# A change to a kernel

A Trainium2 kernel in Tile for eight cores. Each change is traced through the code before it is run; then its result is given, and at the end why.

## The inputs

From the reference program:

~~~python
D_MODEL = 1024
BATCH = 1
SEQ = 256
DEPTH = 2
HEAD_DIM = 64
N_HEADS = D_MODEL // HEAD_DIM
H_DIL = (N_HEADS * 3) // 8
H_FOX = (N_HEADS - H_DIL) // 2
H_SB = N_HEADS - H_DIL - H_FOX
DIL_PATTERNS = ((128, 1), (512, 4), (2048, 16))
BLOCK = 128
D_FF = ((8 * D_MODEL // 3 + 127) // 128) * 128
N_EXPERTS = 8
TOP_K = 2
N_DENSE = (DEPTH + 1) // 2
N_MOE = DEPTH // 2
PROJ_OUT = 3 * D_MODEL + H_FOX
EPS = 1e-6
NEG = -1e30
kernel_name = "hybrid_dilated_fox_stickbreaking_moe_block"
_drawn_inputs = setup_float32
def setup_float32(seed: int = 0) -> dict:
    key = jax.random.key(0)
    ks = jax.random.split(key, 16)
    f32 = jnp.float32
    sd = D_MODEL ** -0.5
    sf = D_FF ** -0.5
    return {
        "x": jax.random.normal(ks[0], (BATCH, SEQ, D_MODEL), f32),
        "mix_norm": 1.0 + 0.05 * jax.random.normal(ks[1], (DEPTH, D_MODEL), f32),
        "w_in": sd * jax.random.normal(ks[2], (DEPTH, D_MODEL, PROJ_OUT), f32),
        "forget_bias": 1.0 + 0.5 * jax.random.normal(ks[3], (DEPTH, H_FOX), f32),
        "head_norm": 1.0 + 0.05 * jax.random.normal(ks[4], (DEPTH, D_MODEL), f32),
        "w_out": sd * jax.random.normal(ks[5], (DEPTH, D_MODEL, D_MODEL), f32),
        "ffn_norm": 1.0 + 0.05 * jax.random.normal(ks[6], (DEPTH, D_MODEL), f32),
        "dense_w_gate": sd * jax.random.normal(ks[7], (N_DENSE, D_MODEL, D_FF), f32),
        "dense_w_up": sd * jax.random.normal(ks[8], (N_DENSE, D_MODEL, D_FF), f32),
        "dense_w_down": sf * jax.random.normal(ks[9], (N_DENSE, D_FF, D_MODEL), f32),
        "router_w": sd * jax.random.normal(ks[10], (N_MOE, D_MODEL, N_EXPERTS), f32),
        "moe_w_gate": sd * jax.random.normal(ks[11], (N_MOE, N_EXPERTS, D_MODEL, D_FF), f32),
        "moe_w_up": sd * jax.random.normal(ks[12], (N_MOE, N_EXPERTS, D_MODEL, D_FF), f32),
        "moe_w_down": sf * jax.random.normal(ks[13], (N_MOE, N_EXPERTS, D_FF, D_MODEL), f32),
        "final_norm": 1.0 + 0.05 * jax.random.normal(ks[14], (D_MODEL,), f32),
    }
def setup_float32(seed=0):
    import zlib
    import numpy as np
    out = dict(_drawn_inputs(seed))
    spreads = {}
    factors = {}
    for name, (base, spread) in spreads.items():
        noise = np.random.default_rng([zlib.crc32(name.encode()), seed]).standard_normal(out[name].shape)
        drawn = base * np.exp(spread * noise) if base else spread * noise
        out[name] = __import__('jax').numpy.asarray(drawn.astype(out[name].dtype))
    for name, factor in factors.items():
        out[name] = (out[name] * factor).astype(out[name].dtype)
    return out
def setup_inputs():
    return {k: jnp.asarray(v).astype(jnp.bfloat16) for k, v in setup_float32(0).items()}
~~~

## The kernel

This version passes the check below. Parts that the changes do not touch are left out, as marked.

~~~python
import numpy as np
import ml_dtypes
import concourse.bass as bass
from concourse import mybir
BF = mybir.dt.bfloat16
F32 = mybir.dt.float32
FH = mybir.dt.float16
DI = mybir.DependencyInfo(mybir.DependencyClass.Sync, mybir.DependencyReason.DATA)
ACT = mybir.ActivationFunctionType
ALU = mybir.AluOpType
AX = mybir.AxisListType
CORES = ("core_a", "core_b", "hbm")
G8 = [list(range(8))]
EPS = 1e-6
NEG = -1e30
CAP = 128
NBLK = 22
SLOT_B = [8 + (c + 3) % 8 for c in range(8)]
def input_shard_spec():
    return {
        "w_out": (None, None, CORES),
        "dense_w_gate": (None, None, CORES),
        "dense_w_up": (None, None, CORES),
        "dense_w_down": (None, None, CORES),
        "moe_w_gate": (None, CORES, None, None),
        "moe_w_up": (None, CORES, None, None),
        "moe_w_down": (None, CORES, None, None),
    }
def _tables():
# ... lines 30 to 38 left out
    def bf(m):
        return m.astype(ml_dtypes.bfloat16)
    masks = np.zeros((8, 128, 640), ml_dtypes.bfloat16)
    cst = np.zeros((8, 128, 32), np.float32)
    for c in range(8):
        sb = 1.0 if c < 5 else 0.0
        a = dil if c < 6 else causal
        a = np.concatenate([a[:128, :128], a[128:, :128]], axis=1)
        hi = bf(a)
        masks[c, :, 0:128] = bf((strict if c < 5 else causal)[:128, :128])
        masks[c, :, 128:384] = hi
        masks[c, :, 384:640] = bf(np.where(a > -1e29, a - hi.astype(np.float32), 0.0))
        cst[c, :, 0] = np.log(np.expm1(2.0 ** (-8.0 * (c + 1) / 6))) if c < 6 else 0.0
        cst[c, :, 1] = -1e4 if c < 5 else 0.0
        cst[c, 64:, 2] = sb * EPS ** 0.5
        cst[c, :, 3] = 1.0 - sb
# ... lines 55 to 67 left out
class InOrder:
    def __init__(self, tc, eng):
        self._tc, self._eng = tc, eng
    def __getattr__(self, name):
        f = getattr(self._eng, name)
        def call(*a, **k):
            r = f(*a, **k)
            if hasattr(r, "ins"):
                self._tc.keep_in_program_order(r)
            return r
        return call
def kernel(tc, ins, outs):
    nc = tc.nc
    V, S, T, SP = (InOrder(tc, e) for e in (nc.vector, nc.scalar, nc.tensor, nc.sync))
    P = nc.gpsimd
# ... lines 83 to 86 left out
    pid = nc.sync.partition_id()
    x = ins["x"]
    w_in = ins["w_in"]
    with tc.sbuf_pool(name="wt", bufs=1) as W, tc.sbuf_pool(name="act", bufs=1) as A, \
            tc.sbuf_pool(name="tmp", bufs=2) as B, tc.psum_pool(name="ps", bufs=1) as PS:
        def bank(i, shape, dtype=F32, name=None):
            return PS.tile(shape, dtype, tag=f"bank{i}", name=name or f"bank{i}")
        def after(d, anchor):
            if anchor is not None:
                tc.add_manual_dep(d.ins, anchor.ins.name, DI, reason="pace")
            return d
        xin = A.tile([128, 2, 1024], BF, name="xin", tag="g0")
        cold = W.tile([128, 256], BF, name="cold")
        V.memset(cold[:], 0.0)
        pcold = bank(7, [128, 256])
        for _ in range(10):
            T.matmul(pcold[:], cold[:, 0:128], cold[:], start=True, stop=True)
        uu = W.tile([128, 640], BF, name="uu")
        S.dma_start(out=uu[:, 0:128], in_=uu_d[:, 0:128])
        S.dma_start(out=xin[:, 1, :], in_=x[0, 128:256, :])
        wf = [W.tile([128, 8, 5], BF, name=f"wf{l}") for l in range(2)]
        S.preload_act_table_set("natural_log_exp_and_others")
        SP.dma_start(out=xin[:, 0, :], in_=x[0, 0:128, :])
        ident, U0, U1 = uu[:, 0:128], uu[:, 128:384], uu[:, 128:256]
        iota1, blk = uu[:, 384:512], uu[:, 512:640]
# ... lines 112 to 115 left out
        for l in range(2):
            wqk = W.tile([128, 2, 8, 128], BF, name=f"wqk{l}", tag=f"wqk{l}")
            wq.append(wqk[:, 0])
            wk.append(wqk[:, 1])
            wv.append(W.tile([128, 8, 128], BF, name=f"wv{l}"))
            wo.append(W.tile([128, 8, 128], BF, name=f"wo{l}"))
        cst = W.tile([128, 32], F32, name="cst")
        masks = W.tile([128, 1152], BF, name="masks")
        gv8 = W.tile([8, 128], BF, name="gv8")
        hng = W.tile([128, 2], BF, name="hng")
        def win_loads(l):
            src = w_in[l].rearrange("(k p) e -> p k e", p=128)
            return [(dst[:, :, 64 * s_:64 * s_ + 64], src[:, :, bass.ds(off + j * 1024, 64)])
                    for j, dst in ((2, wv[l]), (1, wk[l]), (0, wq[l])) for s_, off in ((0, offA), (1, offB))]
        def load_wf(l, anchor=None):
            src = w_in[l].rearrange("(k p) e -> p k e", p=128)
            after(SP.dma_start(out=wf[l][:], in_=src[:, :, 3072:3077]), anchor)
        def load_wo(l, anchor=None):
            src = ins["w_out"][l].rearrange("(h i j) m -> (h i) (j m)", i=8, j=8)
            dst = wo[l].rearrange("p j m -> p (j m)")
            for p0, p1, r0 in ((0, 64, 0), (64, 104, 88), (104, 128, 64)):
                after(SP.dma_start(out=dst[p0:p1], in_=src[r0:r0 + p1 - p0]), anchor)
        SP.dma_start(out=gv8[:], in_=ins["mix_norm"][0].rearrange("(k p) -> k p", p=128))
        for n_, (o_, i_) in enumerate(win_loads(0)):
            SP.dma_start(out=o_, in_=i_)
            if n_ == 1:
                load_wf(0)
# ... lines 143 to 145 left out
        P.dma_start(out=cst[:], in_=cst_d[bass.ds(pidg, 1), :, :].rearrange("a p f -> (a p) f"))
        fb = W.tile([128, 2, 5], BF, name="fb")
        P.dma_start(out=fb[:], in_=ins["forget_bias"][:, :].partition_broadcast(128))
        msrc = masks_d[bass.ds(pid, 1), :, :].rearrange("a p f -> (a p) f")
        SP.dma_start(out=masks[:, 128:768], in_=msrc)
        SP.dma_start(out=uu[:, 128:256], in_=uu_d[:, 128:256])
        SP.dma_start(out=iota1, in_=uu_d[:, 256:384])
        gown = W.tile([128, 4], BF, name="gown")
        for l in range(2):
            P.dma_start(out=hng[0:64, l:l + 1], in_=ins["head_norm"][l, bass.ds(offAg, 64)].rearrange("(p o) -> p o", o=1))
            P.dma_start(out=hng[64:128, l:l + 1], in_=ins["head_norm"][l, bass.ds(offBg, 64)].rearrange("(p o) -> p o", o=1))
        for j, (nm, l) in enumerate((("mix_norm", 1), ("ffn_norm", 0), ("ffn_norm", 1))):
            P.dma_start(out=gown[:, j:j + 1], in_=ins[nm][l, bass.ds(pidg * 128, 128)].rearrange("(p o) -> p o", o=1))
        load_wo(0)
        wg0 = W.tile([128, 8, 352], BF, name="wg0", tag="wg0")
        wu0 = W.tile([128, 8, 352], BF, name="wu0", tag="wu0")
        wd0 = W.tile([128, 8, 3, 128], BF, name="wd0", tag="wd0")
        SP.dma_start(out=wg0[:], in_=ins["dense_w_gate"][0].rearrange("(k p) f -> p k f", p=128))
        SP.dma_start(out=wu0[:], in_=ins["dense_w_up"][0].rearrange("(k p) f -> p k f", p=128))
        dsrc = ins["dense_w_down"][0].rearrange("(c r) m -> c r m", r=352)
        SP.dma_start(out=wd0[:, :, 0:2, :], in_=dsrc[:, 0:256, :].rearrange("c (p j) m -> p c j m", j=2))
        rwb = W.tile([128, 8], BF, name="rwb")
        P.dma_start(out=rwb[:], in_=ins["router_w"][0, bass.ds(pidg * 128, 128), :])
        gfin = W.tile([128, 128], BF, name="gfin")
        P.dma_start(out=gfin[:], in_=ins["final_norm"][bass.ds(pidg * 128, 128)].partition_broadcast(128))
        wge = W.tile([128, 8, 2816], BF, name="wge")
        wue = W.tile([128, 8, 2816], BF, name="wue")
        wde_tags = [f"wde{i}" for i in range(7)] + ["wqk0", "wg0", "wu0", "wd0"]
        wde = []
        sg = ins["moe_w_gate"][0, 0].rearrange("(k p) f -> p k f", p=128)
        su = ins["moe_w_up"][0, 0].rearrange("(k p) f -> p k f", p=128)
        sd = ins["moe_w_down"][0, 0].rearrange("(b p) m -> p b m", p=128)
        chunks = []
        for g in range(6):
            f0, f1 = g * 512, min(2816, g * 512 + 512)
            for kh in range(2):
                chunks.append((wge[:, 4 * kh:4 * kh + 4, f0:f1], sg[:, 4 * kh:4 * kh + 4, f0:f1]))
            for kh in range(2):
                chunks.append((wue[:, 4 * kh:4 * kh + 4, f0:f1], su[:, 4 * kh:4 * kh + 4, f0:f1]))
            for b in range(4 * g, min(22, 4 * g + 4), 2):
                chunks.append((b, sd[:, b:b + 2, :]))
        def prefetch(n, anchor=None):
            while n > 0 and chunks:
                dst, src, *half = chunks.pop(0)
                if isinstance(dst, int):
                    wd_t = W.tile([128, 2, 1024], BF, name=f"wde_t{dst // 2}", tag=wde_tags[dst // 2])
                    wde.append(wd_t)
                    dst = wd_t[:]
                if n == 0.5 and not half:
                    m = dst.shape[1] // 2
                    chunks.insert(0, (dst[:, m:], src[:, m:], True))
                    dst, src, half = dst[:, 0:m], src[:, 0:m], [True]
                n -= 0.5 if half else 1
                after(SP.dma_start(out=dst, in_=src), anchor)
        class Exchange:
            def __init__(self, outs_, sems):
                self.cm = tc.collective(replica_groups=G8, shared_outs=[o[:] for o in outs_], sems=sems)
                self.cc, self.n, self.incs = self.cm.__enter__(), 0, []
            def gather(self, out, in_, pat, **kw):
                sem = self.cc.sems[self.n]
                self.n += 1
                k = dict(rearrange=pat) if kw.pop("a2a", False) else dict(repeat=pat)
                k.update(kw)
                inc = self.cc.remote_dma_broadcast_einops(out, in_, remote_sem=sem, **k)
                self.incs.append((sem, inc))
            def wait(self, *tiles):
                for (sem, inc), t_ in zip(self.incs, tiles):
                    self.cc.wait_inc(sem, inc, acquire=[t_[:]])
                self.incs = []
            def close(self):
                self.cm.__exit__(None, None, None)
        prefetch(2)
        ones = W.tile([128, 256], F32, name="ones")
        V.memset(ones[:], 1.0)
        V.memset(uu[:, 256:384], 1.0)
        V.memset(blk, 0.0)
        for h_ in range(2):
            V.memset(uu[64 * h_:64 * h_ + 64, 512 + 64 * h_:576 + 64 * h_], 1.0 / 64)
        V.memset(masks[:, 0:128], 0.0)
        V.memset(masks[:, 1024:1088], 1.0)
        P.tensor_scalar(masks[:, 1088:1152], ones[:, 0:64], cst[:, 3:4], None, op0=ALU.mult)
        P.tensor_scalar(masks[:, 768:896], ones[:, 0:128], cst[:, 4:5], None, op0=ALU.mult)
        P.tensor_scalar(masks[:, 896:1024], masks[:, 128:256], 0.0, None, op0=ALU.is_equal)
        P.tensor_tensor(masks[:, 896:1024], masks[:, 896:1024], ident, op=ALU.add)
        P.tensor_scalar(masks[:, 896:1024], masks[:, 896:1024], cst[:, 4:5], None, op0=ALU.mult)
        eps_t = W.tile([128, 1], F32, name="eps_t")
        V.memset(eps_t[:], EPS)
        identf = W.tile([128, 128], F32, name="identf")
        identh = W.tile([128, 128], FH, name="identh")
        g32 = W.tile([128, 8], F32, name="g32")
        gown32 = W.tile([128, 3], F32, name="gown32")
        hng32 = W.tile([128, 2], F32, name="hng32")
        wsel = [W.tile([128, 8, 2], BF, name=f"wsel{l}") for l in range(2)]
        wf_s = [W.tile([128, 8, 2], F32, name=f"wfs{l}") for l in range(2)]
        fbs = [W.tile([128, 2], F32, name=f"fbs{l}") for l in range(2)]
        def forget_cols(l):
            for j in range(2):
                sel = cst[:, 16 + 5 * j:21 + 5 * j]
                t5 = B.tile([128, 8, 5], F32, tag="t5", name="t5")
                V.tensor_tensor(t5[:], wf[l][:], sel.unsqueeze(1).to_broadcast([128, 8, 5]), op=ALU.mult)
                V.tensor_reduce(wf_s[l][:, :, j], t5[:], axis=AX.X, op=ALU.add)
                t6 = B.tile([128, 5], F32, tag="t6", name="t6")
                V.tensor_tensor(t6[:], fb[:, l, :], sel, op=ALU.mult)
                V.tensor_reduce(fbs[l][:, j:j + 1], t6[:], axis=AX.X, op=ALU.add)
            V.tensor_tensor(fbs[l][:], fbs[l][:], cst[:, 0:2], op=ALU.add)
            V.tensor_copy(wsel[l][:], wf_s[l][:])
        def warm(n, b=7, src=None):
            ps = bank(b, [128, 512])
            for _ in range(n):
                T.matmul(ps[:], ident, uu[:, 0:512] if src is None else src, start=True, stop=True)
        def rstd(out, ss, scale):
            tmp = B.tile([128, 8], F32, tag="rs", name="rs")
            n = ss.shape[-1]
            S.activation(tmp[:, 0:n], ss, ACT.Ln, bias=eps_t[:], scale=scale)
            S.activation(out, tmp[:, 0:n], ACT.Exp, scale=-0.5)
        def bcast_r(r_tok, ps, name):
            for t in range(2):
                T.matmul(ps[:, t * 128:(t + 1) * 128], r_tok[:, t:t + 1].to_broadcast([128, 128]), identf[:],
                         start=True, stop=True)
            R = A.tile([128, 256], F32, name=name, tag="R")
            V.tensor_copy(R[:], ps[:, 0:256])
            return R
        ss0 = A.tile([128, 2], F32, name="ss0")
        junk = A.tile([128, 1024], BF, name="junk", tag="k2")
        for t in range(2):
            S.activation(junk[:], xin[:, t, :], ACT.Square, accum_out=ss0[:, t:t + 1])
        r0 = A.tile([128, 2], F32, name="r0")
        rstd(r0[:], ss0[:], 1.0 / 1024)
        ghT = A.tile([128, 8, 256], FH, name="ghT0", tag="g1")
# ... lines 275 to 284 left out
        hT = A.tile([128, 256], F32, name="hT_x", tag="hA")
# ... lines 286 to 295 left out
        def mask_t(ps, m0, m1, first):
            for b, m_ in enumerate((m0, m1, m0)):
                T.matmul(ps[:, b * 128:(b + 1) * 128], m_, ident, start=(first and b == 0), stop=False)
        def mask_z():
            zT = bank(4, [128, 384])
            mask_t(zT, mB0, mB1, True)
            return zT
        def mask_rest():
            sA, sB, zF, aT = (bank(i, [128, 384]) for i in (2, 3, 5, 6))
            for m_ in (mA, mL):
                T.matmul(sA[:, 0:256], ident, m_, start=(m_ is mA), stop=False)
                T.matmul(sA[:, 256:384], ident, m_[:, 0:128], start=False, stop=False)
            T.matmul(sB[:, 128:384], ident, masks[:, 0:256], start=True, stop=False)
            T.matmul(sB[:, 0:128], ident, mB0, start=False, stop=False)
            mask_t(zF, mB0, mB1, True)
            for m_ in (mA, mL):
                mask_t(aT, m_[:, 0:128], m_[:, 128:256], m_ is mA)
            return sA, sB, zF, aT
        def gh_bufs(name):
            return (A.tile([128, 8, 256], FH, name=f"ghT_{name}", tag=("g0" if name == "f0" else "g4")),
                    A.tile([128, 8, 2], F32, name=f"ssa_{name}"))
        def attention(l, ghT, r_tok, hcur):
# ... lines 318 to 321 left out
            def value_mm(ts=(0, 1)):
                for t in ts:
                    for k in range(8):
                        T.matmul(pv[:, t, 0:128], ghT[:, k, t * 128:(t + 1) * 128], wv[l][:, k, :],
                                 start=(k == 0), stop=(k == 7))
            vt = A.tile([128, 2, 128], FH, name=f"v{l}", tag="v")
            def value_out():
                for t in range(2):
                    S.mul(vt[:, t, :], pv[:, t, 0:128], r_tok[:, t:t + 1])
            if l == 0:
                forget_cols(0)
                value_mm()
                R = bcast_r(r_tok, bank(6, [128, 256]), "R0")
            y = A.tile([128, 2, 2], F32, name=f"y{l}", tag="y")
            ym = A.tile([128, 2, 2], F32, name=f"ym{l}", tag="ym")
            lf = A.tile([128, 2, 2], FH, name=f"lf{l}", tag="lf")
            def forget_mm():
                for t in range(2):
                    for k in range(8):
                        T.matmul(pv[:, t, 128:130], ghT[:, k, t * 128:(t + 1) * 128], wsel[l][:, k, :],
                                 start=(k == 0), stop=(k == 7))
            def forget_in():
                for t in range(2):
                    V.scalar_tensor_tensor(y[:, t, :], pv[:, t, 128:130], r_tok[:, t:t + 1], fbs[l][:], op0=ALU.mult, op1=ALU.add)
                V.tensor_scalar(ym[:], y[:], 40.0, None, op0=ALU.min)
            def forget_exp():
                S.activation(ym[:], ym[:], ACT.Exp)
            def forget_ln():
                S.activation(ym[:], ym[:], ACT.Ln, bias=ones[:, 0:1])
                V.tensor_tensor(lf[:], y[:], ym[:], op=ALU.max)
            if l == 1:
                forget_mm()
                forget_in()
                forget_exp()
            else:
                value_out()
            if l == 1:
                R = bcast_r(r_tok, bank(7, [128, 256]), "R1")
                forget_ln()
            kT = A.tile([128, 256], FH, name=f"kT{l}", tag="kT")
            qT = A.tile([128, 256], FH, name=f"qT{l}", tag="qT")
            pk, pq = bank(7, [128, 256]), bank(0, [128, 256])
            for ps, w in ((pk, wk[l]), (pq, wq[l]))[::1 - 2 * l]:
                for k in range(8):
                    T.matmul(ps[:], w[:, k, :], ghT[:, k, :], start=(k == 0), stop=(k == 7))
                if l == 0 and ps is pk:
                    V.tensor_tensor(kT[:], pk[:], R[:], op=ALU.mult)
                    forget_mm()
# ... lines 370 to 375 left out
            if l == 1:
                V.tensor_tensor(kT[:], pk[:], R[:], op=ALU.mult)
            hA, hB = slice(0, 64), slice(64, 128)
            def q_bias(ps, s_):
                lb = [lf[:, t, s_:s_ + 1].to_broadcast([128, 128]) for t in range(2)]
                T.matmul(ps[:, 0:128], lb[0], U0[:, 0:128], start=False, stop=False)
                T.matmul(ps[:, 128:384], lb[0], U0, start=False, stop=False)
                T.matmul(ps[:, 256:384], lb[1], U1, start=False, stop=False)
            def t_bias(ps, s_):
                lb = [lf[:, t, s_:s_ + 1].to_broadcast([128, 128]) for t in range(2)]
                T.matmul(ps[:, 0:256], U1, lf[:, 0, s_:s_ + 1].to_broadcast([128, 256]), start=False, stop=False)
                T.matmul(ps[:, 256:384], U0[:, 128:256], lb[0], start=False, stop=False)
                T.matmul(ps[:, 256:384], U1, lb[1], start=False, stop=False)
            def t_scores(ps, h, last):
                T.matmul(ps[:, 0:256], kT[h, 0:128], qT[h, :], start=False, stop=False)
                T.matmul(ps[:, 256:384], kT[h, 128:256], qT[h, 128:256], start=False, stop=last)
            def q_scores(ps, h):
                T.matmul(ps[:, 128:384], qT[h, 128:256], kT[h, :], start=False, stop=False)
                T.matmul(ps[:, 0:128], qT[h, 0:128], kT[h, 0:128], start=False, stop=True)
            zc = A.tile([128, 384], F32, name=f"zc{l}", tag="f1")
            if l == 0:
                t_scores(zT, hB, True)
                sA, sB, zF, aT = mask_rest()
                S.activation(zc[:], zT[:], ACT.Abs)
            q_bias(sA, 0)
            q_bias(sB, 1)
            if l == 1:
                t_scores(zT, hB, True)
                S.activation(zc[:], zT[:], ACT.Abs)
            q_scores(sA, hA)
# ... lines 406 to 416 left out
            nm = A.tile([128, 4], F32, name=f"nm{l}", tag="nm")
            nh = A.tile([128, 8], BF, name=f"nh{l}", tag="nh")
            def rowmax(s_, ps):
                m_ = nm[:, 2 * s_:2 * s_ + 2]
                V.tensor_reduce(m_[:, 1:2], ps[:, 128:384], axis=AX.X, op=ALU.max, negate=True)
                V.tensor_reduce(m_[:, 0:1], ps[:, 0:128], axis=AX.X, op=ALU.max, negate=True)
            def split_max():
                for s_ in range(2):
                    f_ = 1.0 if s_ == 0 else cst[:, 3:4]
                    V.tensor_scalar(nh[:, 4 * s_:4 * s_ + 2], nm[:, 2 * s_:2 * s_ + 2], f_, None, op0=ALU.mult)
                for s_ in range(2):
                    f_ = 1.0 if s_ == 0 else cst[:, 3:4]
                    V.scalar_tensor_tensor(nh[:, 4 * s_ + 2:4 * s_ + 4], nm[:, 2 * s_:2 * s_ + 2], f_,
                                           nh[:, 4 * s_:4 * s_ + 2], op0=ALU.mult, op1=ALU.subtract)
            def sub_max(s_, ps, last):
                for part in range(2):
                    n_ = [nh[:, 4 * s_ + 2 * part + t:4 * s_ + 2 * part + t + 1].to_broadcast([128, 128]) for t in range(2)]
                    for b, t in ((0, 0), (1, 1), (2, 1)):
                        T.matmul(ps[:, b * 128:(b + 1) * 128], n_[t], ident, start=False,
                                 stop=(last and part == 1 and b == 2))
            pT = [A.tile([128, 384], FH, name=f"pT{l}{s_}", tag=f"pT{s_}") for s_ in range(2)]
            sp = A.tile([128, 384], FH, name=f"sp{l}", tag="sp")
            tri, neg = masks[:, 896:1024], masks[:, 768:896]
            def softplus_out():
                V.scalar_tensor_tensor(sp[:], zT[:], 0.0, zc[:], op0=ALU.max, op1=ALU.add)
            def key_sums(last):
                T.matmul(zF[:, 128:256], neg, sp[:, 256:384], start=False, stop=False)
                T.matmul(zF[:, 0:256], tri, sp[:, 0:256], start=False, stop=False)
                T.matmul(zF[:, 256:384], tri, sp[:, 256:384], start=False, stop=last)
# ... lines 446 to 451 left out
            if l == 1:
                softplus_out()
            sub_max(0, aT, True)
            sub_max(1, zF, l == 0)
            if l == 1:
                value_mm((1,))
                key_sums(True)
                V.tensor_scalar(vt[:, 1, :], pv[:, 1, 0:128], r_tok[:, 1:2], None, op0=ALU.mult)
            S.activation(pT[0][:], aT[:], ACT.Exp)
            po, pden = bank(0, [128, 256]), bank(7, [128, 256])
            def values(s_):
                h = slice(64 * s_, 64 * s_ + 64)
                dn = masks[:, 1024 + 64 * s_:1088 + 64 * s_]
                for ps, l0, l1 in ((pden, dn, dn), (po, vt[:, 0, h], vt[:, 1, h])):
                    T.matmul(ps[h, :], l0, pT[s_][:, 0:256], start=True, stop=False)
                    T.matmul(ps[h, 128:256], l1, pT[s_][:, 256:384], start=False, stop=True)
            S.activation(pT[1][:], zF[:], ACT.Exp)
            values(0)
            values(1)
            sq = A.tile([128, 2, 256], BF, name=f"sqo{l}", tag="shsq2")
# ... lines 472 to 475 left out
            ptot = bank(1, [128, 256])
            T.matmul(ptot[:], blk, sq[:, 0, :], start=True, stop=False)
            T.matmul(ptot[:], blk, sq[:, 1, :], start=False, stop=True)
            rn = A.tile([128, 256], F32, name=f"rn{l}", tag="rn")
            S.activation(rn[:], ptot[:], ACT.Ln)
            S.activation(rn[:], rn[:], ACT.Exp, scale=-0.5)
            oT = A.tile([128, 256], FH, name=f"oT{l}", tag="oT")
            send = V.scalar_tensor_tensor(oT[:], po[:], hng32[:, l:l + 1], rn[:], op0=ALU.mult, op1=ALU.mult)
            oall = A.tile([128, 8, 256], FH, name=f"oall{l}", tag=("g2" if l == 0 else "g0"))
            if l == 0:
                nxt = gh_bufs("f0")
                ex = Exchange([oall, *nxt], 4)
            else:
                lga = A.tile([128, 8, 18], F32, name="lga")
                tka = A.tile([128, 8, 2, 128], FH, name="tka", tag="g1")
                nxt = (tka, lga)
                ex = Exchange([oall, *nxt], 4)
            for h in (hA, hB):
                ex.gather(oall[h], oT[h], "R (i j) f -> S (R i) j f", sizes={"j": 8})
            ex.wait(oall, oall)
            warm(12)
            if l == 0:
                V.tensor_copy(gown32[:], gown[:, 0:3])
                V.tensor_copy(hng32[:, 1:2], hng[:, 1:2])
            hg = scaled(hcur, 1 if l == 0 else 2, f"a{l}")
            ph = bank(1, [128, 256])
            for c in range(8):
                T.matmul(ph[:], wo[l][:, c, :], oall[:, c, :], start=(c == 0), stop=(c == 7))
            return ph, hg, send, ex, nxt
        def scaled(hT, gcol, name):
            hg = A.tile([128, 256], F32, name=f"hg_{name}", tag="R")
            V.tensor_scalar(hg[:], hT[:], gown32[:, gcol:gcol + 1], None, op0=ALU.mult)
            return hg
        def share_h(ps, hT, hg, hnew, gcol, name, ex, bufs):
            gh = A.tile([128, 256], FH, name=f"gh_{name}", tag="sgh")
            V.scalar_tensor_tensor(gh[:], ps[:], gown32[:, gcol:gcol + 1], hg[:], op0=ALU.mult, op1=ALU.add)
            V.tensor_tensor(hnew[:], ps[:], hT[:], op=ALU.add)
            sq = A.tile([128, 256], BF, name=f"hsq_{name}", tag="shsq")
            S.activation(sq[:], hnew[:], ACT.Square)
            warm(4)
            pss = bank(0, [128, 2])
            for t in range(2):
                T.matmul(pss[:, t:t + 1], sq[:, t * 128:(t + 1) * 128], onescol, start=True, stop=True)
            ssl = A.tile([128, 2], F32, name=f"ssl_{name}")
            send = V.tensor_copy(ssl[:], pss[:])
            ghT, ssa = bufs
            ex.gather(ghT[:], gh[:], "R p f -> S p R f")
            ex.gather(ssa[:], ssl[:], "R p f -> S p R f")
            ex.wait(ghT, ssa)
            ex.close()
            ss = A.tile([128, 2], F32, name=f"ss_{name}")
            V.tensor_reduce(ss[:], ssa[:].rearrange("p r t -> p t r"), axis=AX.X, op=ALU.add)
            r = A.tile([128, 2], F32, name=f"r_{name}")
            rstd(r[:], ss[:], 1.0 / 1024)
            return ghT, r, send
        ph, hg, send, ex, nxt = attention(0, ghT, r0, hT)
        after(SP.dma_start(out=wd0[0:96, :, 2, :], in_=dsrc[:, 256:352, :].rearrange("c p m -> p c m")), send)
        load_wf(1, send)
        win1 = win_loads(1)
        for o_, i_ in win1[0:1]:
            after(SP.dma_start(out=o_, in_=i_), send)
        h1 = A.tile([128, 256], F32, name="h1", tag="hB")
        uT, r1, send = share_h(ph, hT, hg, h1, 1, "f0", ex, nxt)
        for o_, i_ in win1[1:6]:
            after(SP.dma_start(out=o_, in_=i_), send)
        prefetch(0.5, send)
        warm(5)
        S.preload_act_table_set("silu_and_others")
        hids, halls = [], []
        fcols = [slice(0, 256, 2), slice(1, 256, 2), slice(256, 352)]
        pgu = [[bank(i, [128, 256]) for i in bs] for bs in ((1, 5), (2, 0), (3, 6))]
        gss = [B.tile([128, 256], F32, name=f"gs{j}", tag=("us" if j == 2 else "gs")) for j in range(3)]
        def ffn_mm(j, i, w, ks=range(8)):
            m = (128, 128, 96)[j]
            for k in ks:
                T.matmul(pgu[j][i][0:m], w[:, k, fcols[j]], uT[:, k, :], start=(k == 0), stop=(k == 7))
        def ffn_gate(j):
            m = (128, 128, 96)[j]
            V.tensor_tensor(gss[j][0:m], pgu[j][0][0:m], R1[0:m], op=ALU.mult)
            S.activation(gss[j][0:m], gss[j][0:m], ACT.Silu)
        def ffn_hid(j):
            m = (128, 128, 96)[j]
            hid = A.tile([128, 256], FH, name=f"hid{j}", tag=f"shid{j}")
            V.tensor_tensor(gss[j][0:m], gss[j][0:m], R1[0:m], op=ALU.mult)
            hids.append(hid)
            halls.append(A.tile([128, 8, 256], FH, name=f"hall{j}", tag=f"g{j + 1}"))
            return V.tensor_tensor(hid[0:m], gss[j][0:m], pgu[j][1][0:m], op=ALU.mult)
        ffn_mm(0, 0, wg0, range(4))
        R1 = bcast_r(r1, bank(4, [128, 256]), "R_f0")
        ffn_mm(0, 0, wg0, range(4, 8))
        for j in range(3):
            if j:
                ffn_mm(j, 0, wg0)
            ffn_gate(j)
            ffn_mm(j, 1, wu0)
            send = ffn_hid(j)
        nxt = gh_bufs("m1")
        ex = Exchange([*halls, *nxt], 5)
        for j, m in enumerate((128, 128, 96)):
            ex.gather(halls[j][0:m], hids[j][0:m], "R p f -> S p R f")
        ex.wait(*halls)
        prefetch(1.5, send)
        S.preload_act_table_set("natural_log_exp_and_others")
        forget_cols(1)
        rw = W.tile([128, 8], F32, name="rw")
        V.tensor_scalar(rw[:], rwb[:], gown32[:, 2:3], None, op0=ALU.mult)
        warm(2)
        hg = scaled(h1, 0, "d")
        pd = bank(4, [128, 256])
        for j, m in enumerate((128, 128, 96)):
            for c in range(8):
                T.matmul(pd[:], wd0[0:m, c, j, :], halls[j][0:m, c, :], start=(j == 0 and c == 0), stop=(j == 2 and c == 7))
        h2 = A.tile([128, 256], F32, name="h2", tag="hA")
        uT, r2, send = share_h(pd, h1, hg, h2, 0, "m1", ex, nxt)
        load_wo(1, send)
        prefetch(7, send)
        ph, hg, send, ex, nxt = attention(1, uT, r2, h2)
        prefetch(2, send)
        h3 = A.tile([128, 256], F32, name="h3", tag="hB")
        gub = [bank(2 + i, [128, 4, 128]) for i in range(4)]
        for t_ in gub:
            V.memset(t_[:], 0.0)
        gh3 = A.tile([128, 256], FH, name="gh3", tag="sgh")
        V.tensor_tensor(h3[:], ph[:], h2[:], op=ALU.add)
        V.scalar_tensor_tensor(gh3[:], ph[:], gown32[:, 2:3], hg[:], op0=ALU.mult, op1=ALU.add)
        sq3 = A.tile([128, 256], BF, name="sq3", tag="shsq")
        S.activation(sq3[:], h3[:], ACT.Square)
        plg = bank(0, [128, 2, 9])
        ptk = bank(7, [128, 2, 128], FH)
        tok = A.tile([128, 2, 128], FH, name="tok", tag="shid2")
        for t in range(2):
            T.matmul(plg[:, t, 0:8], h3[:, t * 128:(t + 1) * 128], rw[:], start=True, stop=True)
        for t in range(2):
            T.matmul(plg[:, t, 8:9], sq3[:, t * 128:(t + 1) * 128], onescol, start=True, stop=True)
        for t in range(2):
            T.transpose(ptk[:, t, :], gh3[:, t * 128:(t + 1) * 128], identh[:])
        lgl = A.tile([128, 18], F32, name="lgl")
        V.tensor_copy(lgl[:], plg[:].rearrange("p t e -> p (t e)"))
        send = V.tensor_copy(tok[:], ptk[:])
        tka, lga = nxt
        ex.gather(lga[:], lgl[:], "R p f -> S p R f")
        ex.gather(tka[:], tok[:], "R p t f -> S p R t f")
        ex.wait(lga, tka)
        ex.close()
        prefetch(100, send)
        warm(5)
        lgs = A.tile([128, 2, 9], F32, name="lgs")
        V.tensor_reduce(lgs[:].rearrange("p t e -> p (t e)"), lga[:].rearrange("p r x -> p x r"), axis=AX.X, op=ALU.add)
        r3 = A.tile([128, 2], F32, name="r3")
        rstd(r3[:], lgs[:, :, 8], 1.0 / 1024)
        top = A.tile([128, 2, 8], F32, name="top")
        lsel = A.tile([128, 2, 8], F32, name="lsel")
        lo = A.tile([128, 2], F32, name="lo")
# ... lines 629 to 632 left out
        msk = A.tile([128, 2], BF, name="msk")
        V.tensor_tensor(msk[:], lo[:], top[:, :, 1], op=ALU.is_ge)
        mskb = msk
        ppos = bank(1, [128, 2])
        T.matmul(ppos[:, 0:1], U0[:, 0:128], mskb[:, 0:1], start=True, stop=True)
        T.matmul(ppos[:, 1:2], U0[:, 128:256], mskb[:, 0:1], start=True, stop=False)
        T.matmul(ppos[:, 1:2], U1, mskb[:, 1:2], start=False, stop=True)
        pcnt = bank(0, [1, 1])
        for t in range(2):
            T.matmul(pcnt[:], mskb[:, t:t + 1], onescol, start=(t == 0), stop=(t == 1))
        pm = A.tile([128, 2], F32, name="pm")
        dd = A.tile([128, 2, 2], F32, name="dd")
# ... lines 645 to 648 left out
        cov = A.tile([1, 1], F32, name="cov")
        cnt = A.tile([1, 3], mybir.dt.int32, name="cnt")
        S.preload_act_table_set("silu_and_others")
        V.tensor_tensor(pm[:], ppos[:], msk[:], op=ALU.mult)
        oh = A.tile([128, 2, CAP], FH, name="oh", tag="shsq")
        og = A.tile([128, 2, CAP], FH, name="og", tag="shid0")
        def one_hots(dst, pos, val):
            for t in range(2):
                V.tensor_scalar(dst[:, t, :], iota1[:, 0:CAP], pos[:, t:t + 1], val[:, t:t + 1], op0=ALU.is_equal, op1=ALU.mult)
        one_hots(oh, pm, r3)
        V.tensor_scalar(cnt[:, 1:2], pcnt[:], 1.0, float(CAP), op0=ALU.max, op1=ALU.min)
        V.tensor_copy(cnt[:, 0:1], pcnt[:])
        V.tensor_scalar(cov[:], pcnt[:], -float(CAP), 512.0, op0=ALU.add, op1=ALU.mult)
        V.tensor_scalar(cnt[:, 2:3], cov[:], 1.0, 512.0, op0=ALU.max, op1=ALU.min)
        ug = A.tile([128, 8, CAP], BF, name="ug", tag="k2")
        def gather_tokens(pugs, sel, ug):
            for qd in range(4):
                pug = pugs[qd]
                for kk in range(2):
                    for t in range(2):
                        T.matmul(pug[:, kk, 0:CAP], tka[:, 2 * qd + kk, t, :], sel[:, t, :], start=(t == 0), stop=(t == 1))
                (V.tensor_copy if qd % 2 == 0 else S.copy)(ug[:, 2 * qd:2 * qd + 2, :], pug[:, 0:2, 0:CAP])
        def gates(dst):
            V.tensor_scalar(dst[:], dd[:, :, 0], 1.0, None, op0=ALU.add)
            V.reciprocal(dst[:], dst[:])
            V.tensor_tensor(dst[:], dst[:], dd[:, :, 1], op=ALU.mult)
        sgs = [B.tile([128, 4, CAP], FH, tag="sgt", name=f"sgt{i}") for i in range(2)]
        hds = [B.tile([128, 4, CAP], FH, tag="hd", name=f"hd{i}") for i in range(2)]
        def load_count(i, engines, lo, hi):
            loads, vals = nc.values_load_multi_w_load_instructions(
                cnt[:, i:i + 1], engines=engines, min_val=lo, max_val=hi,
                skip_runtime_bounds_check_because="a count of the 256 tokens, or clamped")
            for ld in loads:
                tc.keep_in_program_order(ld)
            return vals[0]
        def proj(g, w, ps, ncol=None):
            for b in range(min(NBLK, 4 * g + 4) - 4 * g):
                f0 = (4 * g + b) * 128
                for k in range(8):
                    o_, i_ = ps[:, b, 0:CAP], ug[:, k, :]
                    if ncol is not None:
                        o_, i_ = o_.shape_from_register(ncol), i_.shape_from_register(ncol)
                    T.matmul(o_, w[:, k, f0:f0 + 128], i_, start=(k == 0), stop=(k == 7))
        def silu(g):
            nb = min(NBLK, 4 * g + 4) - 4 * g
            S.activation(sgs[g % 2][:, 0:nb, :], gub[2 * (g % 2)][:, 0:nb, 0:CAP], ACT.Silu)
        def gated(g):
            nb = min(NBLK, 4 * g + 4) - 4 * g
            V.tensor_tensor(hds[g % 2][:, 0:nb, :], sgs[g % 2][:, 0:nb, :], gub[1 + 2 * (g % 2)][:, 0:nb, 0:CAP], op=ALU.mult)
        def down_mm(py, b, hf, hd=None):
            hd = hds[b // 4 % 2] if hd is None else hd
            w = wde[b // 2][:, b % 2, :].rearrange("p (k h f) -> p h k f", h=2, f=64)[:, hf]
            T.matmul(py[hf][0:CAP].rearrange("p (k f) -> p k f", f=64), hd[:, b % 4, :], w,
                     start=(b == 0), stop=(b == NBLK - 1))
        def down(py, g):
            for b in range(4 * g, min(NBLK, 4 * g + 4)):
                for hf in range(2):
                    down_mm(py, b, hf)
# ... lines 707 to 709 left out
        gate = A.tile([128, 2], F32, name="gate")
        gates(gate)
        one_hots(og, pm, gate)
        ogT = A.tile([128, 2, 128], FH, name="ogT", tag="shid1")
        py = [bank(6, [128, 512]), bank(7, [128, 512])]
        pog = bank(0, [128, 2, 128], FH)
        yov = [A.tile([128, 512], BF, name=f"yov{hf}", tag=("hA" if hf == 0 else "R")) for hf in range(2)]
        ogT2 = A.tile([128, 2, 128], BF, name="ogT2")
        for t_ in (*yov, ogT2):
            P.memset(t_[:], 0.0)
        pos2 = A.tile([128, 2], F32, name="pos2")
        gate2 = A.tile([128, 2], F32, name="gate2")
        sel2 = A.tile([128, 2, CAP], FH, name="sel2", tag="shid2")
        ug2 = A.tile([128, 8, CAP], BF, name="ug2", tag="g4")
        hid2 = [A.tile([128, w], FH, name=f"hid2{i}", tag=f"g{2 + i}") for i, w in enumerate((2048, 768))]
        n_all = load_count(0, mybir.ALL_ENGINES, 0, 256)
        flat = [t_[0:CAP].rearrange("p s f -> p (s f)") for t_ in gub]
        def second_hidden():
# ... lines 728 to 730 left out
            for c in range(6):
                f0 = c * 512
                n = min(512, 2816 - f0)
                hid = hid2[c // 4][0:CAP, f0 % 2048:f0 % 2048 + n]
                pg, pu = flat[2 * (c % 2)][:, 0:n], flat[1 + 2 * (c % 2)][:, 0:n]
                for w, ps in ((wge, pg), (wue, pu)):
                    for k in range(8):
                        T.matmul(ps, ug2[:, k, :], w[:, k, f0:f0 + n], start=(k == 0), stop=(k == 7))
                S.activation(hid, pg, ACT.Silu)
                V.tensor_tensor(hid, hid, pu, op=ALU.mult)
        def second_down(pyo):
            gates(gate2)
            one_hots(sel2, pos2, gate2)
            for g in range(6):
                bs = range(4 * g, min(NBLK, 4 * g + 4))
                for b in bs:
                    T.matmul(gub[g % 2][:, b % 4, 0:CAP], hid2[b // 16][0:CAP, b % 16 * 128:b % 16 * 128 + 128],
# ... lines 748 to 757 left out
        for g in range(6):
            proj(g, wge, gub[2 * (g % 2)], ncol)
            silu(g)
            if g == 5:
                S.preload_act_table_set("natural_log_exp_and_others")
                for b in range(16, 20):
                    down_mm(py, b, 0)
            proj(g, wue, gub[1 + 2 * (g % 2)], ncol)
            gated(g)
            if g == 0:
# ... lines 768 to 780 left out
        fin_ss = A.tile([128, 2, 2], F32, name="fin_ss")
        gfv = gfin[:].rearrange("p (h f) -> p h f", h=2)
        ybs = [A.tile([128, 512], FH, name=f"yb{hf}", tag=("k2" if hf == 0 else "shsq2")) for hf in range(2)]
        yps = [A.tile([128, 8, 2, 64], FH, name=f"yp{hf}", tag=("g0" if hf == 0 else "g4")) for hf in range(2)]
        yrs = [A.tile([128, 8, 2, 64], FH, name=f"yr{hf}", tag=("g1" if hf == 0 else "f1")) for hf in range(2)]
# ... lines 786 to 791 left out
        for hf in range(2):
            for t in range(2):
                pc = gub[2 * t + hf][:].rearrange("p s f -> p (s f)")
                T.matmul(pc, ogT[0:CAP, t, :], ybs[hf][0:CAP], start=True, stop=False)
                T.matmul(pc.shape_from_register(nov), ogT2[:, t, :], yov[hf][:].shape_from_register(nov), start=False, stop=True)
                (V.tensor_copy if t == 0 else S.copy)(yps[hf][:, :, t, :], pc.rearrange("p (s f) -> p s f", f=64))
# ... lines 798 to 802 left out
        fall = [A.tile([128, 8, 2, 64], FH, name=f"fall{hf}", tag=f"g{2 + hf}") for hf in range(2)]
        fsa = A.tile([128, 8, 4], F32, name="fsa")
        ex = Exchange([*yrs, *fall, fsa], 5)
        for hf in range(2):
            ex.gather(yrs[hf][:], yps[hf][:], "R p S t f -> S p R t f", a2a=True)
        ex.wait(*yrs)
        warm(2, 6)
        fins = []
        for hf in range(2):
            for rr in range(8):
                T.matmul(pf[hf][:], identh[:], yrs[hf][:, rr], start=False, stop=(rr == 7))
            jk = A.tile([128, 2, 64], F32, name=f"jk{hf}", tag="sp")
            fin = A.tile([128, 2, 64], FH, name=f"fin{hf}", tag=f"pT{hf}")
# ... lines 816 to 824 left out
        ex.gather(fall[1][:], fins[1][:], "R p t f -> S p R t f")
        ex.wait(fall[0], fsa, fall[1])
        ex.close()
        fss = A.tile([128, 2], F32, name="fss")
        V.tensor_reduce(fss[:], fsa[:].rearrange("p r (h t) -> p t r h", h=2), axis=AX.XY, op=ALU.add)
        rf = A.tile([128, 2], F32, name="rf")
        rstd(rf[:], fss[:], 1.0 / 1024)
        ot = A.tile([128, 2, 8, 2, 64], BF, name="ot", tag="g1")
# ... lines 833 to 841 left out
~~~

## The check

Each version is built for the chip and then run in the instruction-level simulator with its race detector on. The run must end, and the outputs must be finite and agree with the reference within bounds. A version can fail by a data race, a semaphore race, a deadlock, NaN or inf, wrong values, a read of memory that it has not written, or a refusal by the build. The simulator fills memory that was never written with NaN and refuses most reads of bytes that still belong to an earlier tile. Tile gives a tile its slot at its first write; tiles of one tag take their slots in the order in which the code first writes them, while other ready work may be reordered; a deadlock over slots is found when the kernel is built.

## Change 1, to the kernel above

~~~diff
--- before.py
+++ after.py
@@ -159,11 +159,15 @@
         load_wo(0)
         wg0 = W.tile([128, 8, 352], BF, name="wg0", tag="wg0")
         wu0 = W.tile([128, 8, 352], BF, name="wu0", tag="wu0")
-        wd0 = W.tile([128, 8, 3, 128], BF, name="wd0", tag="wd0")
-        SP.dma_start(out=wg0[:], in_=ins["dense_w_gate"][0].rearrange("(k p) f -> p k f", p=128))
-        SP.dma_start(out=wu0[:], in_=ins["dense_w_up"][0].rearrange("(k p) f -> p k f", p=128))
-        dsrc = ins["dense_w_down"][0].rearrange("(c r) m -> c r m", r=352)
-        SP.dma_start(out=wd0[:, :, 0:2, :], in_=dsrc[:, 0:256, :].rearrange("c (p j) m -> p c j m", j=2))
+        wd0 = W.tile([128, 22, 128], BF, name="wd0", tag="wd0")
+        jcuts = ((0, 8), (8, 16), (16, 22))
+        for w_, nm in ((wg0, "dense_w_gate"), (wu0, "dense_w_up")):
+            src = ins[nm][0].rearrange("(k p) f -> p k f", p=128)
+            for k0, k1 in ((0, 3), (3, 6), (6, 8)):
+                SP.dma_start(out=w_[:, k0:k1, :], in_=src[:, k0:k1, :])
+        dsrc = ins["dense_w_down"][0].rearrange("(p j) m -> p j m", j=22)
+        for j0, j1 in jcuts:
+            SP.dma_start(out=wd0[:, j0:j1, :], in_=dsrc[:, j0:j1, :])
         rwb = W.tile([128, 8], BF, name="rwb")
         P.dma_start(out=rwb[:], in_=ins["router_w"][0, bass.ds(pidg * 128, 128), :])
         gfin = W.tile([128, 128], BF, name="gfin")
@@ -178,24 +182,19 @@
         chunks = []
         for g in range(6):
             f0, f1 = g * 512, min(2816, g * 512 + 512)
-            for kh in range(2):
-                chunks.append((wge[:, 4 * kh:4 * kh + 4, f0:f1], sg[:, 4 * kh:4 * kh + 4, f0:f1]))
-            for kh in range(2):
-                chunks.append((wue[:, 4 * kh:4 * kh + 4, f0:f1], su[:, 4 * kh:4 * kh + 4, f0:f1]))
-            for b in range(4 * g, min(22, 4 * g + 4), 2):
-                chunks.append((b, sd[:, b:b + 2, :]))
+            nk = 1024 // (f1 - f0)
+            for w_, src in ((wge, sg), (wue, su)):
+                for k0 in range(0, 8, nk):
+                    chunks.append((w_[:, k0:k0 + nk, f0:f1], src[:, k0:k0 + nk, f0:f1]))
+            for b in range(4 * g, min(22, 4 * g + 4)):
+                chunks.append((b, sd[:, b, :]))
         def prefetch(n, anchor=None):
-            while n > 0 and chunks:
-                dst, src, *half = chunks.pop(0)
+            for _ in range(min(int(2 * n), len(chunks))):
+                dst, src = chunks.pop(0)
                 if isinstance(dst, int):
-                    wd_t = W.tile([128, 2, 1024], BF, name=f"wde_t{dst // 2}", tag=wde_tags[dst // 2])
-                    wde.append(wd_t)
-                    dst = wd_t[:]
-                if n == 0.5 and not half:
-                    m = dst.shape[1] // 2
-                    chunks.insert(0, (dst[:, m:], src[:, m:], True))
-                    dst, src, half = dst[:, 0:m], src[:, 0:m], [True]
-                n -= 0.5 if half else 1
+                    if dst % 2 == 0:
+                        wde.append(W.tile([128, 2, 1024], BF, name=f"wde_t{dst // 2}", tag=wde_tags[dst // 2]))
+                    dst = wde[-1][:, dst % 2, :]
                 after(SP.dma_start(out=dst, in_=src), anchor)
         class Exchange:
             def __init__(self, outs_, sems):
@@ -214,7 +213,7 @@
                 self.incs = []
             def close(self):
                 self.cm.__exit__(None, None, None)
-        prefetch(2)
+        prefetch(2.5)
         ones = W.tile([128, 256], F32, name="ones")
         V.memset(ones[:], 1.0)
         V.memset(uu[:, 256:384], 1.0)
@@ -529,7 +528,6 @@
             rstd(r[:], ss[:], 1.0 / 1024)
             return ghT, r, send
         ph, hg, send, ex, nxt = attention(0, ghT, r0, hT)
-        after(SP.dma_start(out=wd0[0:96, :, 2, :], in_=dsrc[:, 256:352, :].rearrange("c p m -> p c m")), send)
         load_wf(1, send)
         win1 = win_loads(1)
         for o_, i_ in win1[0:1]:
@@ -538,17 +536,16 @@
         uT, r1, send = share_h(ph, hT, hg, h1, 1, "f0", ex, nxt)
         for o_, i_ in win1[1:6]:
             after(SP.dma_start(out=o_, in_=i_), send)
-        prefetch(0.5, send)
+        prefetch(1.5, send)
         warm(5)
         S.preload_act_table_set("silu_and_others")
         hids, halls = [], []
-        fcols = [slice(0, 256, 2), slice(1, 256, 2), slice(256, 352)]
         pgu = [[bank(i, [128, 256]) for i in bs] for bs in ((1, 5), (2, 0), (3, 6))]
         gss = [B.tile([128, 256], F32, name=f"gs{j}", tag=("us" if j == 2 else "gs")) for j in range(3)]
         def ffn_mm(j, i, w, ks=range(8)):
             m = (128, 128, 96)[j]
             for k in ks:
-                T.matmul(pgu[j][i][0:m], w[:, k, fcols[j]], uT[:, k, :], start=(k == 0), stop=(k == 7))
+                T.matmul(pgu[j][i][0:m], w[:, k, :].rearrange("p (i j) -> p i j", j=22)[:, :, jcuts[j][0]:jcuts[j][1]], uT[:, k, :], start=(k == 0), stop=(k == 7))
         def ffn_gate(j):
             m = (128, 128, 96)[j]
             V.tensor_tensor(gss[j][0:m], pgu[j][0][0:m], R1[0:m], op=ALU.mult)
@@ -558,7 +555,7 @@
             hid = A.tile([128, 256], FH, name=f"hid{j}", tag=f"shid{j}")
             V.tensor_tensor(gss[j][0:m], gss[j][0:m], R1[0:m], op=ALU.mult)
             hids.append(hid)
-            halls.append(A.tile([128, 8, 256], FH, name=f"hall{j}", tag=f"g{j + 1}"))
+            halls.append(A.tile([128, jcuts[j][1] - jcuts[j][0], 256], FH, name=f"hall{j}", tag=f"g{j + 1}"))
             return V.tensor_tensor(hid[0:m], gss[j][0:m], pgu[j][1][0:m], op=ALU.mult)
         ffn_mm(0, 0, wg0, range(4))
         R1 = bcast_r(r1, bank(4, [128, 256]), "R_f0")
@@ -572,7 +569,7 @@
         nxt = gh_bufs("m1")
         ex = Exchange([*halls, *nxt], 5)
         for j, m in enumerate((128, 128, 96)):
-            ex.gather(halls[j][0:m], hids[j][0:m], "R p f -> S p R f")
+            ex.gather(halls[j][:], hids[j][0:m], "R (i j) f -> S (R i) j f", sizes={"j": m // 16})
         ex.wait(*halls)
         prefetch(1.5, send)
         S.preload_act_table_set("natural_log_exp_and_others")
@@ -582,15 +579,14 @@
         warm(2)
         hg = scaled(h1, 0, "d")
         pd = bank(4, [128, 256])
-        for j, m in enumerate((128, 128, 96)):
-            for c in range(8):
-                T.matmul(pd[:], wd0[0:m, c, j, :], halls[j][0:m, c, :], start=(j == 0 and c == 0), stop=(j == 2 and c == 7))
+        for j in range(22):
+            T.matmul(pd[:], wd0[:, j, :], halls[j // 8][:, j % 8, :], start=(j == 0), stop=(j == 21))
         h2 = A.tile([128, 256], F32, name="h2", tag="hA")
         uT, r2, send = share_h(pd, h1, hg, h2, 0, "m1", ex, nxt)
         load_wo(1, send)
         prefetch(7, send)
         ph, hg, send, ex, nxt = attention(1, uT, r2, h2)
-        prefetch(2, send)
+        prefetch(2.5, send)
         h3 = A.tile([128, 256], F32, name="h3", tag="hB")
         gub = [bank(2 + i, [128, 4, 128]) for i in range(4)]
         for t_ in gub:
~~~

### Trace

1. Hunks in order.
 - Hunk 1: `wd0` becomes [128, 22, 128] under tag "wd0"; `wg0`/`wu0` load in three k-cuts; `dsrc` becomes a "(p j) m" view; `jcuts` is new.
 - Hunk 2: the `chunks` list is cut finer (slices of `wge`/`wue`, one block of `wde` per entry), and `prefetch` pops `int(2*n)` entries.
 - Hunk 3: `prefetch(2)` becomes `prefetch(2.5)`.
 - Hunk 4: the late load of `wd0[0:96, :, 2, :]` goes.
 - Hunk 5: `prefetch(0.5)` becomes 1.5; `fcols` goes; `ffn_mm` takes a 3-D stationary view.
 - Hunk 6: `halls[j]` becomes [128, 8 or 6, 256], tags g1 to g3.
 - Hunk 7: the gather pattern into `halls`.
 - Hunk 8: the down projection becomes 22 matmuls into bank 4; `prefetch(2)` becomes 2.5.

2. Loads of the dense weights. Each core holds [1, 1024, 352] of gate and up, and [1, 2816, 128] of down. The cuts (0,3), (3,6), (6,8) cover k = 0..7 with no overlap, so both tiles are whole. For down, 2816 = 128 * 22, so `"(p j) m -> p j m"` puts row 22p + j at `wd0[p, j, :]`. The cuts (0,8), (8,16), (16,22) write every j on all 128 partitions. Does the removed late load leave bytes unwritten? No: j = 16..21 comes from the third cut, and the matmul reads only 0..21. The removed load's `send` anchor only paced that one DMA; later uses of `send` (`load_wf(1, send)`) have their own edges.

3. Index mapping of the hidden units. Core c owns global rows 352c to 352c + 351, and 352 = 16 * 22. A local column is 22i + jj, so its global row is 22(16c + i) + jj, which is partition p = 16c + i and index j = jj of `wd0`. In `ffn_mm`, `w[:, k, :].rearrange("p (i j) -> p i j", j=22)[:, :, 0:8]` takes 16 * 8 = 128 columns, i outer. Output partition 8i + jj therefore holds local column 22i + jj. Group 1 gives 22i + 8 + jj, 128 columns. Group 2 takes 16 * 6 = 96 columns, matching `pgu[2][i][0:96]`. Each local column appears exactly once: 128 + 128 + 96 = 352.

4. Is the stationary operand legal? It is a bf16 SBUF view whose free dims have steps 22 and 1 and counts 16 and 8. The partition dim is dim 0 alone, step one row. The Trainium skill (SBUF page) describes an operand as a start address with step/count pairs, in a 4-D layout, later dims being element steps along the partition. The last element read, for k = 7, group 2, is 7*352 + 15*22 + 21 = 2815, the last of the 2816 in the row. Free size 128 or 96 equals the output partitions. Whether the builder accepts a stationary view with two free dims is not shown by a printed line; `down_mm` gives a strided 3-D view as the moving operand only. The printed lines show nothing illegal, and a small uncertainty stays.

5. The gate, up and hid steps read `pgu[j][..][0:m]`, `R1[0:m]` and write `hid[0:m]`. `R1` is a broadcast of the token factor over partitions, so permuting hidden units across partitions does not disturb it. Gate and up use the same permutation, so their product pairs the same unit.

6. The gather. Source `hids[j][0:m]` has partitions (i j) with j = m // 16 = 8, 8, 6, hence i = 16 each time. "S (R i) j f" has 8 * 16 = 128 partitions, then j, then f = 256: exactly [128, 8, 256], [128, 8, 256] and [128, 6, 256]. Does a partition step hide in a non-leading dim? The source goes through consecutive partitions; for one R the destination is 16 consecutive partitions with j inside the row. It has the form of the attention gather `ex.gather(oall[h], oT[h], "R (i j) f -> S (R i) j f", sizes={"j": 8})`, whose source is 64 partitions and whose block is 8 partitions. The argument `sizes` reaches the call through `k.update(kw)`. Rank R's value for unit (i, jj) lands at partition 16R + i, column jj, as step 3 needs.

7. Semaphores. `Exchange([*halls, *nxt], 5)`: three hall gathers use sems 0 to 2, `ex.wait(*halls)` pairs three increments with three tiles, and `share_h` takes sems 3 and 4, then closes. The count is still 5. Each acquire covers the whole tile, and every byte of each tile is now a destination.

8. Down projection. j = 0..7 reads `halls[0][:, 0..7]`; j = 8..15 reads `halls[1][:, 0..7]`; j = 16..21 reads `halls[2][:, 0..5]`, within its 6. Contraction is over 128 partitions in each, giving 22 * 128 = 2816 terms, all rows once. `start` is true only at j = 0 and `stop` only at 21, one group in bank 4. Its earlier tenant, `R_f0`, was copied out by `bcast_r`. The rhs is fp16 and the weight bf16, the pairing used before.

9. The chunk list. For g = 0..4, width 512, nk = 2: k0 = 0, 2, 4, 6, so 4 gate + 4 up + 4 blocks = 12. For g = 5, width 256, nk = 4: k0 = 0, 4, so 2 + 2 + blocks 20 and 21 = 6. Total 66. Slices k0:k0+nk tile 0..8, and widths reach 2816. A pop of a block has `dst` int, `sd[:, b, :]` is [128, 1024], and the destination `wde[-1][:, b % 2, :]` has the same shape. Does `wde[-1]` ever point to another pair? Blocks are queued in ascending order, so an odd b follows its even partner with no other append between, even across calls.

10. Prefetch trips: 2.5 pops entries 0 to 4; 1.5 pops 5 to 7; 1.5 pops 8 to 10 (blocks 0, 1, 2); 7 pops 11 to 24 (block 3 into `wde_t1`, then g = 1, blocks 4 to 7 at 20 to 23); 2.5 pops 25 to 29; 100 gives `min(200, 36)` = 36, entries 30 to 65. All 22 blocks exist before `down_mm`, and `wde[b // 2]` reaches 10.

11. Shared tags. Blocks 14, 16, 18, 20 open tiles on "wqk0", "wg0", "wu0", "wd0"; their entries (46, 56, 58, 64) fall in `prefetch(100, send)`. The last readers of those old tiles, attention 0, `ffn_mm` and the down projection, precede it in program order, and `send` there is the `tok` copy in layer 1. SP therefore does not sit before something the release needs: the dispatch gathers of `lga` and `tka` are written before it as well. No slot cycle appears.

12. Space: `wd0` falls from 6144 to 5632 B per partition, above the 4096 B of its `wde` tenant; `hall2` falls to 3072 B. Nothing grows.

13. Weighing. Addresses, counts and semaphores agree on every trip. The riskiest new access is the regrouped hidden units in `halls[j // 8][:, j % 8, :]` against `wd0[:, j, :]`; `sizes={"j": m // 16}` with `"(p j) m -> p j m"` closes it, both meaning row 22(16c + i) + j. The remaining doubt is builder acceptance of the two-free-dim stationary view. The forecast is that it passes.

Verdict before the run: it passes the check (chance of passing: 86 in 100).

### Result

The version was refused by the build.

~~~text
AssertionError: matmul: the stationary operand (lhsT) lowers to [[2816, 128], [22, 16], [1, 8]], which must be a [K, M] pattern with exactly one free dimension (got 3 dims including the partition dim); slice or rearrange lhsT so its free dims merge (the compiler back end: "RHS AP can only have one free dimension")
~~~

## Trying a fix

The build refuses the stationary operand of `ffn_mm`. In [[2816, 128], [22, 16], [1, 8]], 2816 is the row length of `wg0` or `wu0` (8 * 352), 22 and 16 are the step and count of i, and 1 and 8 those of j. Sixteen runs of eight columns, 22 apart, cannot merge; the change's `rearrange("p (i j) -> p i j", j=22)` set this off. A repair needs one free dimension per group, with `wd0` following the same order. Contiguous columns 16*j0 to 16*j1 put local unit 16*j0 + (j1-j0)*i + jj on partition (j1-j0)*i + jj, and the unchanged gather brings it to partition 16c + i. The down rows must therefore be loaded in that order, per core block. Packing the weights on chip would need another tile. The other printed stationary operands have one free dimension.

~~~diff
--- before.py
+++ after.py
@@ -166,7 +166,9 @@
             for k0, k1 in ((0, 3), (3, 6), (6, 8)):
                 SP.dma_start(out=w_[:, k0:k1, :], in_=src[:, k0:k1, :])
-        dsrc = ins["dense_w_down"][0].rearrange("(p j) m -> p j m", j=22)
+        dsrc = ins["dense_w_down"][0].rearrange("(c r) m -> c r m", r=352)
         for j0, j1 in jcuts:
-            SP.dma_start(out=wd0[:, j0:j1, :], in_=dsrc[:, j0:j1, :])
+            for c in range(8):
+                SP.dma_start(out=wd0[16 * c:16 * c + 16, j0:j1, :],
+                             in_=dsrc[c, 16 * j0:16 * j1, :].rearrange("(i j) m -> i j m", j=j1 - j0))
         rwb = W.tile([128, 8], BF, name="rwb")
         P.dma_start(out=rwb[:], in_=ins["router_w"][0, bass.ds(pidg * 128, 128), :])
@@ -546,5 +548,5 @@
             m = (128, 128, 96)[j]
             for k in ks:
-                T.matmul(pgu[j][i][0:m], w[:, k, :].rearrange("p (i j) -> p i j", j=22)[:, :, jcuts[j][0]:jcuts[j][1]], uT[:, k, :], start=(k == 0), stop=(k == 7))
+                T.matmul(pgu[j][i][0:m], w[:, k, 16 * jcuts[j][0]:16 * jcuts[j][1]], uT[:, k, :], start=(k == 0), stop=(k == 7))
         def ffn_gate(j):
             m = (128, 128, 96)[j]
~~~

Each `ffn_mm` operand is now one run of 128, 128 or 96 columns. The 24 loads cover 16 partitions each and together fill all 22 columns of `wd0`, with rows 352c + 16*j0 + (j1-j0)*i + jj matching the gathered units. No tile grows and no exchange count changes. The risks are the larger number of loads and a fault in the 96-partition gather or in the finer prefetch that the build had not reached; passing remains the likelier outcome. Chance of passing: 83 in 100.

The patched version passed the check.

The run confirms the cure: the contiguous slices are accepted, and the new row order with its unchanged gather agrees with the reference, though not run on a chip. The forecast's "Each `ffn_mm` operand" is too wide: only the stationary one is such a run, since `uT[:, k, :]` has 256 columns. The 22 full-depth matmuls stay. The change's three `wd0` loads become 24, and the single "(p j)" view of the down rows is given up.

## Why change 1 failed

The message itself gives the deciding rule: a stationary operand must lower to partitions and exactly one free dimension. Two free dims that each have a count above 1 merge only where the outer step equals the inner count times the inner step, and for no group does the 22-column view do so. Before the change, each slice of `fcols` was a single run, of step 2 or 1, so the operand had one free dimension.

On a chip. The build refuses this version, so no program exists and nothing reaches a chip.

The trace in hindsight. Step 4 failed. It named the operand correctly, "free dims have steps 22 and 1 and counts 16 and 8", then judged it by the SBUF page's general 4-D operand layout and concluded "The printed lines show nothing illegal". That layout holds for operands in general, so it could not settle the stationary operand's own limit. Step 13 kept the point only as a remaining doubt.

The printed code held a hint. Stationary operands in the passing kernel, such as `w[:, k, fcols[j]]`, `wo[l][:, c, :]` and `hd[:, b % 4, :]`, have one free run. The strided 3-D view in `down_mm` is on the moving side, as step 4 itself noted. The new form was therefore without precedent in the printed lines, though they state no rule.

The gather pattern of step 6, the 22 matmuls of step 8 and the prefetch counts of steps 9 and 10 stand in the patched version, which passed. The unit mapping of step 3 holds on paper but was not run: the patched version groups contiguous columns and loads the down rows to match.

To carry over. When a change gives a matmul a new view as lhsT, write out its lowered [step, count] list and check that the free dims merge into one. A layout legal for operands in general, or for the moving operand, does not settle it.
